# A change to a kernel

A Trainium2 kernel in raw Bass. Each change is traced through the code before it is run; then its result is given, and at the end why.

## The inputs

From the reference program:

~~~python
D_MODEL = 1024
BATCH = 1
SEQ = 256
DEPTH = 1
DEC_BATCH = 8
DEC_SEQ = 1
PAST_LEN = 256
PAGE_SIZE = 128
N_HEADS = 16
N_KV_HEADS = 8
HEAD_DIM = 64
ATT_WIDTH = N_HEADS * HEAD_DIM
KV_WIDTH = N_KV_HEADS * HEAD_DIM
Q_BLOCK = 128
FORGET_BIAS_INIT = 3.0
SSM_EXPAND = 2
D_INNER = SSM_EXPAND * D_MODEL
SSM_HEAD_DIM = 64
SSM_HEADS = D_INNER // SSM_HEAD_DIM
SSM_GROUPS = 4
D_STATE = 128
CONV_WIDTH = 4
CONV_DIM = D_INNER + 2 * SSM_GROUPS * D_STATE
SSD_CHUNK = 128
N_EXPERTS = 16
N_EXPERT_GROUPS = 4
EXPERTS_PER_GROUP = N_EXPERTS // N_EXPERT_GROUPS
TOP_K = 2
D_FF_EXPERT = D_MODEL // 2
IN_SIZES = (ATT_WIDTH, KV_WIDTH, KV_WIDTH, N_HEADS, D_INNER, CONV_DIM, SSM_HEADS, D_MODEL, D_MODEL)
IN_DIM = ATT_WIDTH + 2 * KV_WIDTH + N_HEADS + D_INNER + CONV_DIM + SSM_HEADS + 2 * D_MODEL
EPS = 1e-6
kernel_name = 'fox_ssd_gated_moe_adaln_decode_step'
~~~

The reference program's inputs, by name, type and shape:

~~~text
x_prompt: float32 [1, 256, 1024]
x_sample: float32 [8, 1, 1024]
cache_k: float32 [1, 20, 128, 8, 64]
cache_v: float32 [1, 20, 128, 8, 64]
cache_logf: float32 [1, 20, 128, 16]
state_ssm: float32 [1, 8, 32, 64, 128]
state_conv: float32 [1, 8, 3, 3072]
page_table: int32 [8, 2]
c_prompt: float32 [1, 1024]
c_sample: float32 [8, 1024]
w_mod: float32 [1, 1024, 6144]
b_mod: float32 [1, 6144]
g_norm1: float32 [1, 1024]
g_norm2: float32 [1, 1024]
w_in: float32 [1, 1024, 9264]
b_f: float32 [1, 16]
g_q: float32 [1, 64]
g_k: float32 [1, 64]
conv_w: float32 [1, 4, 3072]
conv_b: float32 [1, 3072]
dt_bias: float32 [1, 32]
a_log: float32 [1, 32]
d_skip: float32 [1, 32]
g_ssm: float32 [1, 2048]
w_pa: float32 [1, 1024, 1024]
w_pb: float32 [1, 2048, 1024]
w_o: float32 [1, 1024, 1024]
w_router: float32 [1024, 16]
b_router: float32 [16]
w_gate: float32 [1, 16, 1024, 512]
w_up: float32 [1, 16, 1024, 512]
w_down: float32 [1, 16, 512, 1024]
~~~

## The kernel

This version passes the check below. Parts that the changes do not touch are left out, as marked.

~~~python
import concourse.bass as bass
from concourse import mybir
from contextlib import ExitStack
F32 = mybir.dt.float32
BF16 = mybir.dt.bfloat16
I32 = mybir.dt.int32
ALU = mybir.AluOpType
ACT = mybir.ActivationFunctionType
AX = mybir.AxisListType
D = 1024
NP, NS = 256, 8
T = NP + NS
NC = NS + 1
KD = D // 128
NH, NKV, HD = 16, 8, 64
PAGE, NPG = 128, 2
KVW = NKV * HD
DI, SH, SG, NST = 2048, 32, 4, 128
CD = DI + 2 * SG * NST
NCB = CD // 128
NXB = DI // 128
HB = SH + NH
NE, EPG, NG, FF = 16, 4, 4, 512
EPS = 1e-6
COL_K, COL_V, COL_F = D, D + KVW, D + 2 * KVW
COL_Z = COL_F + NH
COL_X = COL_Z + DI
COL_DT = COL_X + CD
COL_G = COL_DT + SH
IN_DIM = COL_G + 2 * D
TOK = [(0, 128), (128, 128), (256, NS)]
SW = 256
SLOT = KD * SW
NSLOT = 6
NBANK = 7
BLK = 64
XW = 3 + NP + 4 * NS
XO = XW - 3
def build(nc, t):
    ctx = ExitStack()
    with ctx:
        def sb(name, shape, dt=F32):
            return ctx.enter_context(nc.sbuf_tensor(name, shape, dt))
        def sem(name):
            return ctx.enter_context(nc.semaphore(name))
# ... lines 46 to 63 left out
        thr = sb("round_limits", [1, 4])
        epsc = sb("eps_col", [128, 1])
        vec = sb("vectors", [128, 200])
        gqk = sb("qk_gain", [128, 2])
# ... lines 68 to 86 left out
        exo = sb("expanded", [128, NXB, 2 * NS + 1])
        sm2 = sb("small", [128, 64])
        fdw = sb("head_work", [HB, 3, T])
        mrow = sb("mod_rows", [128, SW])
        stT = sb("conv_states", [128, NCB, 24])
        zsS = sb("z_samples", [128, NXB, NS])
        ARENA = 14464
        ar = sb("arena", [128, ARENA])
        at = [0]
        def part(n):
            o = at[0]
            at[0] += n
            assert at[0] <= ARENA, at[0]
            return ar[:, o:o + n]
        qkT = part(12 * T).rearrange("p (c t) -> p c t", c=12)
        vtok = part(3 * KVW).rearrange("p (a f) -> p a f", a=3)
# ... lines 103 to 105 left out
        pbT = part(4 * 384)
        pb = pbT[:, 0:768].rearrange("p (s k) -> p s k", s=2)
        pT = pbT[:, 768:1536].rearrange("p (s k) -> p s k", s=2)
        vT = pbT[:, 0:4 * T].rearrange("p (c t) -> p c t", c=4)
# ... lines 110 to 140 left out
        gT = ar[:, 0:16 * T].rearrange("p (c t) -> p c t", c=16)
        mslot = [ar[:, 4224 + i * 4096:4224 + (i + 1) * 4096] for i in range(2)] + [yq[:, 0:4096]] + \
                [ring[:, i * 4096:(i + 1) * 4096] for i in range(3)]
        def blocks(a, n):
            return u[:].rearrange("p c t -> p (c t)")[:, a:a + n]
        h2tok = blocks(0, 3 * D).rearrange("p (a d) -> p a d", a=3)
        xg = blocks(3 * D, 2 * D).rearrange("p (k s) -> p k s", k=KD)
# ... lines 148 to 151 left out
        gact = ar[:, 2592:3104]
        aT = ar[:, 3104:3616].rearrange("p (k s) -> p k s", k=4)
        mr = ar[:, 4224 + 2 * 4096:ARENA]
        lgT = mr[:, 0:T]
        def rows3(o, n=NE):
            return mr[:, o:o + 3 * n].rearrange("p (a e) -> p a e", a=3)
        lg, cmb, asg, rank, prg = (rows3(264 + 48 * i) for i in range(5))
        rt = [rows3(504 + 12 * i, 4) for i in range(12)]
# ... lines 160 to 163 left out
        Y = attT
        yout = yq[:, 0:3 * D].rearrange("p (a d) -> p a d", a=3)
        banks = [ctx.enter_context(nc.psum_tensor(f"bank{i}", [128, 512], F32)) for i in range(8)]
        sbank = banks[7]
        jobs = [("cT",), ("vecs",)] + [("xt", a, f) for a in range(3) for f in range(2)]
        jobs += [("ssq", 0), ("mod", 0), ("modt", 0), ("cst", 0), ("cst", 1), ("mod", 1), ("modt", 1), ("fd",)]
# ... lines 170 to 201 left out
        for i, j in enumerate(merge):
            if i % 3 == 2 and i // 3 < NS:
                jobs += [("ssm", i // 3)]
            jobs += [j]
        jobs += [("yn",)]
        jobs += [("pb", i) for i in range(8)] + [("o", i) for i in range(8)]
        jobs += [("ssq", 1), ("lr",), ("lt",)] + [("ht", a, f) for a in range(3) for f in range(2)] + [("rk",)]
        late = [("yt", a, f) for f in range(2) for a in range(3)]
        NOBANK = {"ss", "ssm", "sc"}
# ... lines 211 to 221 left out
        def slots_of(j):
            k = j[0]
            if k == "mod":
                return [("mod", 4 * j[1] + i) for i in range(4)]
            if k in ("q", "k", "v", "xbc", "z", "g"):
                base = {"q": 0, "k": COL_K, "v": COL_V, "xbc": COL_X, "z": COL_Z, "g": COL_G}[k]
                return [("in", base + SW * (j[1] // 2))]
            if k in ("pa", "o"):
                return [(k, j[1] // 2)]
            if k == "pb":
                return [(k, j[1] // 2, 0), (k, j[1] // 2, 1)]
            return []
        loads, last_user = [], {}
        for j in jobs:
            for s in slots_of(j):
                if s not in last_user:
                    loads.append(s)
                last_user[s] = j
        narrow = range(jobs.index(("z", 0)), jobs.index(("y", 1, 7)) + 1)
        slot_at, slot_count, arrived_at, held_by, before = {}, [0] * NSLOT, {}, {}, {}
        z_over = {}
        order = list(range(NSLOT))
        for s in loads:
# ... lines 245 to 247 left out
            if user in narrow:
                order = [i for i in order if i < 4] + [4, 5]
            slot_count[r] += 16 * (4 if s[0] == "pa" else 4 if s[0] == "in" and s[1] < D else 1)
            slot_at[s], arrived_at[s] = r, slot_count[r]
            before[s] = held_by.get(r)
            if r >= 4 and user < narrow[0]:
                z_over[r] = s
            held_by[r] = s
        slot_full = [sem(f"slot_full{i}") for i in range(NSLOT)]
        def slot(s):
            r = slot_at[s]
            return ring[:, r * SLOT:(r + 1) * SLOT].rearrange("p (k n) -> p k n", k=KD)
        small_in = sem("conditions_and_vectors_landed")
        x_in = sem("x_landed")
# ... lines 262 to 335 left out
        kv_full = [sem(f"cache_page_landed{i}") for i in range(4)]
        st_full = [sem(f"state_landed{i}") for i in range(2)]
        st_out = [sem(f"state_stored{i}") for i in range(2)]
        o_fs = sem("ssm_prompt_stored")
        moe_full = [sem(f"expert_matrix_landed{i}") for i in range(6)]
        def stepper(eng, own):
            n = {}
            def link(ins, s=own):
                n[s.name] = n.get(s.name, 0) + 1
                ins.then_inc(s, 1)
                eng.wait_ge(s, n[s.name])
            return link
        def filled(eng, j):
            b, n = bank_of[j]
            eng.wait_ge(bank_filled[b], n)
            return banks[b]
        def release(eng, ins, j):
            b, n = bank_of[j]
            ins.then_inc(bank_read[b], 1)
            eng.wait_ge(bank_read[b], n)
        def read_out(eng, j):
            b, n = bank_of[j]
            eng.wait_ge(bank_read[b], n)
        wmod = t["w_mod"].rearrange("o (k p) n -> p (o k) n", p=128)
        win = t["w_in"].rearrange("o (k p) n -> p (o k) n", p=128)
        wpa = t["w_pa"].rearrange("o (m h s d) n -> (o h) s d m n", h=2, s=2, d=HD)
        wpb = t["w_pb"].rearrange("o (k p) n -> p (o k) n", p=128)
        wo = t["w_o"].rearrange("o (k p) n -> p (o k) n", p=128)
        wg = t["w_gate"].rearrange("o e (k p) n -> (o e) p k n", p=128)
        wu = t["w_up"].rearrange("o e (k p) n -> (o e) p k n", p=128)
        wdn = t["w_down"].rearrange("o e (k p) n -> (o e) p k n", p=128)
        ck = t["cache_k"].rearrange("o g k h d -> (o g) k (h d)")
        cv = t["cache_v"].rearrange("o g k h d -> (o g) k (h d)")
        clf = t["cache_logf"].rearrange("o g k h -> (o g) k h")
        st_d = t["state_ssm"].rearrange("o b (c h) p n -> (o b) (h p) c n", h=2)
        so_d = t["ssm_sample"].rearrange("o b (c h) p n -> (o b) (h p) c n", h=2)
        fs_d = t["ssm_prompt"].rearrange("o b (c h) p n -> (o b) (h p) c n", h=2)
        bc_d = t["bc_scratch"]
        block = ctx.enter_context(nc.Block())
        @block.sync
        def _(sp):
            xp = t["x_prompt"].rearrange("o q d -> (o q) d")
            sp.dma_start(xin[:, 0, :], xp[0:128, :]).then_inc(x_in, 16)
            sp.dma_start(xin[:, 1, :], xp[128:256, :]).then_inc(x_in, 16)
            sp.dma_start(xin[0:NS, 2, :], t["x_sample"].rearrange("b o d -> (b o) d")).then_inc(x_in, 16)
            sp.dma_start(wfd[:, :, 0:SH], win[:, :, COL_DT:COL_DT + SH]).then_inc(late_in, 16)
            sp.dma_start(wfd[:, :, SH:HB], win[:, :, COL_F:COL_F + NH]).then_inc(late_in, 16)
            sp.dma_start(wr[:], t["w_router"].rearrange("(k p) e -> p k e", p=128)).then_inc(late_in, 16)
            for h in range(2):
                sp.dma_start(gqk[64 * h:64 * h + 64, 0:1], t["g_q"].rearrange("o d -> d o")).then_inc(late_in, 16)
                sp.dma_start(gqk[64 * h:64 * h + 64, 1:2], t["g_k"].rearrange("o d -> d o")).then_inc(late_in, 16)
            sp.dma_start(hcol[0:SH, 0:1], t["dt_bias"].rearrange("o d -> d o")).then_inc(late_in, 16)
            sp.dma_start(hcol[SH:HB, 0:1], t["b_f"].rearrange("o d -> d o")).then_inc(late_in, 16)
            sp.dma_start(hcol[0:SH, 1:2], t["a_log"].rearrange("o d -> d o")).then_inc(late_in, 16)
            sp.dma_start(hcol[0:SH, 2:3], t["d_skip"].rearrange("o d -> d o")).then_inc(late_in, 16)
            sp.dma_start(brow[:], t["b_router"].rearrange("(d o) -> d o", o=1)).then_inc(late_in, 16)
            sp.wait_ge(small_in, 16 * 8)
            stored = 0
            def store_states(j):
                nonlocal stored
                while stored < NS and jobs.index(("ssm", stored)) < jobs.index(j):
                    sp.wait_ge(st_new, 2 * stored + 2)
                    sp.dma_start(so_d[stored], sst[stored % 2].rearrange("p (c n) -> p c n", c=NXB))\
                      .then_inc(st_out[stored % 2], 16)
                    stored += 1
            for s in loads:
                if before[s]:
                    store_states(last_user[before[s]])
                    b, use = bank_of[last_user[before[s]]]
                    sp.wait_ge(bank_filled[b], use)
                    if z_over.get(slot_at[s]) == before[s]:
                        sp.wait_ge(zg_done, NXB // 2)
                r, dst, c0 = slot_at[s], slot(s), SW * s[1]
                if s[0] == "mod":
                    sp.dma_start(dst, wmod[:, :, c0:c0 + SW]).then_inc(slot_full[r], 16)
                elif s[0] == "in" and s[1] < D:
                    for q in range(2):
                        for h in range(2):
                            o, c = HD * (2 * q + h), s[1] + HD * (2 * h + q)
                            sp.dma_start(dst[:, :, o:o + HD], win[:, :, c:c + HD]).then_inc(slot_full[r], 16)
                elif s[0] == "in":
                    sp.dma_start(dst, win[:, :, s[1]:s[1] + SW]).then_inc(slot_full[r], 16)
                elif s[0] == "o":
                    sp.dma_start(dst, wo[:, :, c0:c0 + SW]).then_inc(slot_full[r], 16)
                elif s[0] == "pb":
                    sp.dma_start(dst, wpb[:, KD * s[2]:KD * s[2] + KD, c0:c0 + SW]).then_inc(slot_full[r], 16)
                else:
                    dv = dst.rearrange("p (m s) n -> p s m n", s=2)
                    for h in range(2):
                        for q in range(2):
                            sp.dma_start(dv[64 * h:64 * h + 64, q], wpa[h, q, :, :, c0:c0 + SW])\
                              .then_inc(slot_full[r], 16)
            def experts(it, j):
                for i, w in enumerate((wg, wu, wdn)):
                    if it is not None:
                        sp.wait_ge((gate_done, up_done, down_done)[i], it * 2 + 1 if i == 2 else it + 1)
                    else:
                        if i == 0:
                            for q in range(2):
                                sp.wait_ge(st_out[q], 16 * (NS // 2))
                            sp.wait_ge(y_sq, 1)
                        bk, use = bank_of[("pb" if i == 1 else "o", 7)]
                        if i:
                            sp.wait_ge(bank_filled[bk], use)
                    for e in range(2):
                        s = 2 * i + e
                        if it is None and s == 3:
                            bk, use = bank_of[("o", 7)]
                            sp.wait_ge(bank_filled[bk], use)
                        sp.dma_start(mslot[s].rearrange("p (k n) -> p k n", k=KD if i < 2 else FF // 128),
                                     w[2 * j + e]).then_inc(moe_full[s], 16)
            store_states(("o", 7))
            experts(None, 0)
            with sp.Fori(1, NE // 2) as j:
                experts(j, j)
            sp.wait_ge(rk_ready, 1)
            rounds = sp.value_load(rounds_sb[0:1, 0:1], min_val=1, max_val=5)
            with sp.If(rounds > 1):
                with sp.Fori(1, rounds) as r:
                    with sp.Fori(0, NE // 2) as j:
                        experts(r * 8 + j, j)
            for j in late:
                a, f, (t0, n) = j[1], j[2], TOK[j[1]]
                read_out(sp, j)
                dst = t["y_prompt"].rearrange("o q d -> (o q) d")[t0:t0 + n] if a < 2 else \
                    t["y_sample"].rearrange("b o d -> (b o) d")
                sp.dma_start(dst[:, 512 * f:512 * f + 512], yout[0:n, a, 512 * f:512 * f + 512]).then_inc(o_y, 16)
            sp.wait_ge(o_y, 16 * 6)
            sp.wait_ge(o_fs, 64)
            sp.wait_ge(o_small, 16 * 5)
            sp.wait_ge(o_k, 48)
            sp.wait_ge(o_tail, 16 * 12)
        @block.gpsimd
        def _(pool):
            link = stepper(pool, pool_step)
            g = nc.gpsimd
            link(g.memset(ident[:], 0.0))
            link(g.affine_select(out=ident[:], in_=ident[:], compare_op=ALU.not_equal, fill=1.0, base=0,
                                 pattern=[[-1, 128]], channel_multiplier=1), consts)
            link(g.memset(cT[:], 0.0), consts)
            link(g.memset(onesf[:], 1.0))
            link(g.memset(epsc[:], EPS))
            link(g.memset(blk[:], 0.0))
            link(g.memset(blk[0:64, 0:64], 1.0))
            link(g.memset(blk[64:128, 64:128], 1.0), consts)
            link(g.memset(qbd[:], 0.0), qbd_zero)
            link(g.memset(ntri[:], -1.0))
            link(g.affine_select(out=ntri[:], in_=ntri[:], compare_op=ALU.is_ge, fill=0.0, base=-128,
# ... lines 484 to 511 left out
            def page(i):
                return pool.value_load(pgs[0:1, bass.ds(i, 1)], min_val=0, max_val=ck.shape[0] - 1)
            with pool.Fori(0, NS) as b:
                for q in range(NPG):
# ... lines 516 to 518 left out
            for kind, cache in enumerate((ck, cv)):
                for b in range(NS):
                    if kind == 1 or b >= 4:
                        bk, use = bank_of[("sk", b - 4, 1) if kind == 0 else ("sk", b + 4, 1) if b < 4 else ("so", 0)]
                        pool.wait_ge(bank_filled[bk], use)
                    with pool.Fori(0, NPG) as q:
# ... lines 525 to 543 left out
            def load_state(b):
                if b >= 2:
                    pool.wait_ge(st_prod, b - 1)
                pool.dma_start(bc[b % 2], bc_d[b:b + 1, :].to_broadcast([128, 2 * SG * NST]))\
                    .then_inc(bc_full[b % 2], 16)
                if b >= 2:
                    pool.wait_ge(st_out[b % 2], 16 * (b // 2))
                pool.dma_start(sst[b % 2].rearrange("p (c n) -> p c n", c=NXB), st_d[b]).then_inc(st_full[b % 2], 16)
            for b, j in enumerate((("y", 1, 7), ("fs", 3))):
                bk, use = bank_of[j]
# ... lines 554 to 571 left out
        def _(act):
# ... lines 573 to 577 left out
            o = 0
            for name, n in (("b_mod", 48), ("g_norm1", 8), ("g_norm2", 8), ("g_ssm", 16), ("conv_b", 24)):
                act.dma_start(vrow[o:o + n, 0, :], t[name].rearrange("o (k p) -> (o k) p", p=128)).then_inc(small_in, 16)
                o += n
            act.dma_start(vrow[0:96, 1, :], t["conv_w"].rearrange("o w (k p) -> (o w k) p", p=128)).then_inc(small_in, 16)
            act.dma_start(csin[0:24, :], t["state_conv"].rearrange("o b w c -> (o b w) c")).then_inc(st_in, 16)
            act.dma_start(pgs[:], t["page_table"].rearrange("(o b) g -> o (b g)", o=1)).then_inc(pt_in, 16)
            act.wait_ge(small_in, 16 * 8)
            link(fn(crow[0:NC, :], crow[0:NC, :], ACT.Silu), cond_ready)
            def shifted(i):
                for c in range(KD):
                    act.wait_ge(hs_ready, KD * i + c + 1)
                    fn(hT[:, c, 0:NP], u[:, c, 0:NP], ACT.Identity, bias=modT[:, 24 * i + c, NS:NC]).then_inc(h_ready, 1)
            def conv_silu(i):
                act.wait_ge(conv_ready, i + 1)
                link(fn(u[:, i, 0:NP], cacc[:, i % 2, 0:NP], ACT.Silu))
                link(fn(u[:, i, NP:T], cacc[:, i % 2, NP + 3:XO:4], ACT.Silu), u_ready)
            for j in jobs:
                k = j[0]
                if k == "sp":
                    conv_silu(NCB - 1)
                    act.wait_ge(ss_max, 1)
                    link(fn(ps_s, sbank[:, 0:257], ACT.Exp, bias=sm2[:, 8:9], accum_out=sm2[:, 9:10]), ss_exp)
                if k == "lt":
                    act.wait_ge(asg_ready, 1)
                    link(fn(lg, lg, ACT.Exp), rk_exp)
                ps = filled(act, j) if k in ("mod", "ssq", "q", "k", "qn", "kn", "v", "kt", "vt", "pt", "o2", "xbc",
                                             "sk", "sp", "so", "ct", "bs", "bt", "s1", "fs", "z", "g", "yp", "yn",
                                             "ht") else None
                if k == "mod":
                    release(act, fn(mrow[:], ps[:, 0:SW], ACT.Copy), j)
                elif k == "ssq":
                    act.wait_ge(consts, 3)
                    release(act, fn(rs[:, 0, :], ps[:, 0:T], ACT.Sqrt, bias=epsc[:], scale=1.0 / D), j)
                    if j[1] == 1:
                        shifted(1)
                elif k == "fd":
                    shifted(0)
                    read_out(act, j)
                    link(fn(fdw[:, 0, :], fd[:], ACT.Abs))
                    link(fn(hcol[0:SH, 1:2], hcol[0:SH, 1:2], ACT.Exp))
                    link(fn(fdw[:, 0, :], fdw[:, 0, :], ACT.Exp, scale=-1.0), fd_exp)
                    act.wait_ge(fd_sp, 1)
                    for c in range(2):
                        cols = slice(128 * c, 128 * c + 128)
                        link(fn(fdw[0:SH, 1, cols], acsT[0:SH, cols], ACT.Exp,
                                bias=acsT[0:SH, 128 * c + 127:128 * c + 128], scale=-1.0))
                    link(fn(fdw[0:SH, 2, 0:128], fdw[0:SH, 2, 0:128], ACT.Exp))
                    link(fn(ex[:, NS:2 * NS], ex[:, NS:2 * NS], ACT.Exp), fd_e)
                elif k == "ft":
                    read_out(act, j)
                    act.dma_start(t["logf_prompt"].rearrange("o b (a p) h -> p (o b a) h", p=128),
                                  lft[:, 0:2, :]).then_inc(o_small, 16)
                    act.dma_start(t["logf_sample"].rearrange("o b q h -> (o b q) h"), lft[0:NS, 2, :])\
                       .then_inc(o_small, 16)
                elif k in ("q", "k"):
                    release(act, fn(qkT[:, j[1] + (8 if k == "k" else 0), :], ps[:, 0:T], ACT.Copy), j)
                elif k in ("qn", "kn"):
                    if k == "qn":
                        act.wait_ge(qk_ready, 1 + j[1] // 4)
                    release(act, fn(rs[:, j[1] % 4, :], ps[:, 0:T], ACT.Sqrt, bias=epsc[:], scale=1.0 / HD), j)
                elif k == "v":
                    release(act, fn(vT[:, j[1], :], ps[:, 0:T], ACT.Copy), j)
                elif k in ("kt", "vt"):
                    a, (t0, n) = j[1], TOK[j[1]]
                    o, kind = (ktok[0:n, :], "k") if k == "kt" else (vtok[0:n, a, :], "v")
                    if k == "kt" and a:
                        act.wait_ge(o_k, 16 * a)
                    release(act, fn(o, ps[0:n, :], ACT.Copy), j)
                    dst = t[f"{kind}_prompt" if a < 2 else f"{kind}_sample"].rearrange("o b q h d -> (o b q) (h d)")
                    act.dma_start(dst[t0:t0 + n, :] if a < 2 else dst, o).then_inc(o_k if k == "kt" else o_small, 16)
                elif k == "s":
                    p = j[2]
                    act.wait_ge(s_max, 2 * j[1] + p + 1)
                    for q, (lo, hi) in enumerate(((0, 128), (128, 384))):
                        link(fn(pb[:, p, lo:hi], pb[:, p, lo:hi], ACT.Exp, bias=sm2[:, 4 * p + q:4 * p + q + 1],
                                accum_out=sm2[:, 4 * p + 2 + q:4 * p + 3 + q]), s_exp if q else act_step)
                elif k == "pt":
                    release(act, fn(pT[:, j[2], :], ps[:, 0:384], ACT.Copy), j)
# ... lines 657 to 694 left out
                elif k == "ab":
                    a, b = j[1], j[2]
                    if a == 1:
                        filled(act, j)
                        if b >= 2:
                            filled(act, ("y", 1, b - 2))
                        link(fn(ce[:, b % 2, :], banks[bank_of[j][0]][:], ACT.Exp), et_ready)
                    read_out(act, j)
                    link(fn(wd[:, b % 2, :], wd[:, b % 2, :], ACT.Exp), seg_exp)
                elif k == "fs":
                    i = j[1]
# ... lines 706 to 708 left out
                elif k == "z":
                    i = j[1]
                    if i == 0:
                        for w in z_over.values():
                            filled(act, last_user[w])
                    link(fn(zb[:, i, :], ps[:, 0:NP], ACT.Silu))
                    release(act, fn(zsS[:, i, :], ps[:, NP:T], ACT.Silu), j)
                elif k == "ssm":
                    b = j[1]
                    if b == 0:
                        filled(act, ("fs", 3))
                    act.wait_ge(bc_full[b % 2], 16 * (b // 2 + 1))
                    for c in range(NXB):
                        if b and c % 8 == 0:
                            act.wait_ge(st_new, 2 * b - 1 + c // 8)
                        ins = fn(bx[:, NST * c:NST * c + NST], bc[b % 2][:, NST * (c // 4):NST * (c // 4) + NST], ACT.Copy,
# ... lines 725 to 731 left out
                elif k == "yp":
                    release(act, fn(rs[:, j[1], 0:NP], ps[:, 0:NP], ACT.Sqrt, bias=epsc[:], scale=SG / DI), j)
                elif k == "yn":
                    release(act, fn(sm2[:, 32:64], ps[:, 0:32], ACT.Sqrt, bias=epsc[:], scale=SG / DI), j)
                elif k == "ht":
                    a, f, n = j[1], j[2], TOK[j[1]][1]
                    release(act, fn(h2tok[0:n, a, 512 * f:512 * f + 512], ps[0:n, :], ACT.Copy), j)
            def pair(it, t, p):
                act.wait_ge(gate_done, it + 2)
                act.wait_ge(act_ready, it + 1)
                fn(gact, banks[0][:], ACT.Silu).then_inc(silu_ready, 1)
                if p == 0:
                    act.wait_ge(selT_done, t + 2)
                    fn(selT[:, 0, :], banks[2][:, 0:T], ACT.Copy)
                    fn(selT[:, 1, :], banks[3][:, 0:T], ACT.Copy).then_inc(selT_ready, 1)
                act.wait_ge(actT_done, it + 1)
                fn(aT.rearrange("p k s -> p (k s)"), banks[4][:], ACT.Copy).then_inc(actT_ready, 1)
                for q in range(2):
                    act.wait_ge(down_done, it * 2 + (q + 2))
                    fn(outs[:, 512 * q:512 * q + 512], banks[2 + q][:], ACT.Copy).then_inc(out_ready, 1)
            act.wait_ge(rk_ready, 1)
            rounds = act.value_load(rounds_sb[0:1, 0:1], min_val=1, max_val=5)
# ... lines 754 to 761 left out
        def _(dve):
# ... lines 763 to 768 left out
            def square(c):
                v.tensor_tensor(u[:, c, :], xT[:, c, :], xT[:, c, :], ALU.mult).then_inc(sq_ready, 1)
            def normed(i):
                gv, sc, sh = norm_of[i]
                link(v.scalar_tensor_tensor(gsc[:], modT[:, sc:sc + KD, :], 1.0,
                                            vec[:, gv:gv + KD].unsqueeze(2).to_broadcast([128, KD, NC]),
                                            ALU.add, ALU.mult))
                for c in range(KD):
                    v.scalar_tensor_tensor(u[:, c, 0:NP], xT[:, c, 0:NP], gsc[:, c, NS:NC], rs[:, 0, 0:NP],
                                           ALU.mult, ALU.mult).then_inc(hs_ready, 1)
                hs = hT[:, :, NP:T]
                link(v.tensor_tensor(hs, xT[:, :, NP:T], gsc[:, :, 0:NS], ALU.mult))
                link(v.tensor_tensor(hs, hs, rs[:, 0:1, NP:T].to_broadcast([128, KD, NS]), ALU.mult))
                link(v.tensor_tensor(hs, hs, modT[:, sh:sh + KD, 0:NS], ALU.add), h_samples)
            def weigh(a, b):
                dve.wait_ge(seg_exp, 8 * a + b + 1)
                w3 = wd[:, b % 2, :].rearrange("p (h k) -> p h k", h=4)
                link(v.tensor_tensor(w3, w3, cbm[:, b // 2:b // 2 + 1, :].to_broadcast([128, 4, 128]), ALU.mult), w_ready)
            def state_sum(b):
                dve.wait_ge(st_prod, b + 1)
                link(v.tensor_reduce(yT[:, :, NP + b], prod.rearrange("p (c n) -> p c n", c=NXB), AX.X, ALU.add), st_red)
            def first_max(src, m, best, tmp):
                m3 = m.unsqueeze(2).to_broadcast([128, 3, 4])
                link(v.tensor_reduce(m, src, AX.X, ALU.max))
                link(v.tensor_tensor(best, src, m3, ALU.is_equal))
                link(v.tensor_tensor(best, best, w4[:].unsqueeze(1).to_broadcast([128, 3, 4]), ALU.mult))
                link(v.tensor_reduce(tmp, best, AX.X, ALU.max))
                link(v.tensor_tensor(best, best, tmp.unsqueeze(2).to_broadcast([128, 3, 4]), ALU.is_equal))
# ... lines 797 to 830 left out
            for j in jobs:
# ... lines 832 to 839 left out
                elif k == "modt":
                    ps, o = filled(dve, j), KD * j[1]
                    for q in range(2):
# ... lines 843 to 845 left out
                        if q:
                            release(dve, ins, j)
                        else:
                            link(ins)
                    if j[1] == 1:
                        normed(0)
                elif k == "xt":
                    ps, a, f, (t0, n) = filled(dve, j), j[1], j[2], TOK[j[1]]
                    release(dve, v.tensor_copy(xT[:, 4 * f:4 * f + 4, t0:t0 + n],
                                               ps[:, 0:4 * n].rearrange("p (q t) -> p q t", q=4)), j)
                    if a == 2 and f == 1:
                        for c in range(KD):
                            square(c)
# ... lines 859 to 868 left out
                elif k == "fd":
# ... lines 870 to 890 left out
                    for c in range(2):
# ... lines 892 to 894 left out
                        link(v.tensor_tensor_scan(acsT[SH:HB, cols], onesf[SH:HB, :], fd[SH:HB, cols],
                                                  acsT[SH:HB, 127:128] if c else 0.0, ALU.mult, ALU.add))
                    link(v.tensor_scalar(w2[0:SH, 0:128], onesf[0:SH, :], acsT[0:SH, 255:256], None, ALU.mult))
                    link(v.tensor_copy(ex[:, 0:NS], fd[0:SH, NP:T]))
# ... lines 899 to 911 left out
                elif k in ("kn", "qn"):
                    c0 = 8 if k == "kn" else 4 * (j[1] // 4)
                    base = j[1] - j[1] % 4
                    if j[1] % 4 == 0:
# ... lines 916 to 918 left out
                    elif j[1] % 4 == 3:
                        for i in range(4):
                            read_out(dve, (k, base + i))
                        link(v.reciprocal(rs[:], rs[:]))
                        col = gqk[:, 1:2] if k == "kn" else gqk[:, 0:1]
                        link(v.scalar_tensor_tensor(qkT[:, c0:c0 + 4, :], qkT[:, c0:c0 + 4, :], col, rs[:],
                                                    ALU.mult, ALU.mult), qk_ready)
# ... lines 926 to 932 left out
                elif k == "s":
                    ps, p = filled(dve, j), j[2]
                    release(dve, v.tensor_tensor(pb[:, p, :], ps[:, 0:384], cmask[:], ALU.add), j)
                    for q, (lo, hi) in enumerate(((0, 128), (128, 384))):
                        link(v.tensor_reduce(sm2[:, 4 * p + q:4 * p + q + 1], pb[:, p, lo:hi], AX.X, ALU.max, negate=True),
                             s_max if q else dve_step)
                elif k == "sc":
                    p = j[2]
                    dve.wait_ge(s_exp, 2 * j[1] + p + 1)
                    link(v.reciprocal(sm2[:, 4 * p + 2:4 * p + 4], sm2[:, 4 * p + 2:4 * p + 4]))
                    for q, (lo, hi) in enumerate(((0, 128), (128, 384))):
                        link(v.tensor_scalar(pb[:, p, lo:hi], pb[:, p, lo:hi], sm2[:, 4 * p + 2 + q:4 * p + 3 + q], None,
                                             ALU.mult), p_ready if q else dve_step)
                elif k == "xbc":
                    i, x = j[1], xa[:, j[1] % 2, :]
# ... lines 948 to 956 left out
                    for w in range(1, 4):
                        link(v.scalar_tensor_tensor(acc, x[:, w:w + XO], vec[:, 104 + 24 * w + i:105 + 24 * w + i], acc,
                                                    ALU.mult, ALU.add), conv_ready if w == 3 else dve_step)
                elif k == "sk" and j[2] == 1:
                    filled(dve, j)
                    link(v.tensor_copy(ktb[:, j[1] % 2, :, 256], qkT[:, 8:12, NP + j[1]]), kcol_ready)
                elif k == "sp":
                    dve.wait_ge(ss_done, 1)
                    link(v.tensor_reduce(sm2[:, 8:9], sbank[:, 0:257], AX.X, ALU.max, negate=True), ss_max)
                    dve.wait_ge(ss_exp, 1)
                    link(v.reciprocal(sm2[:, 9:10], sm2[:, 9:10]))
# ... lines 968 to 1023 left out
                elif k == "ssm":
                    b = j[1]
                    dve.wait_ge(st_full[b % 2], 16 * (b // 2 + 1))
                    for c in range(NXB):
                        if c % 8 == 0:
# ... lines 1029 to 1097 left out
            def select(t, q):
                dve.wait_ge(selT_done, t + 1)
                for w, m in enumerate((asg, cmb)):
                    for e in range(4):
                        for a in range(3):
                            col = bass.ds(q * 4 + e, 1)
                            ins = v.tensor_scalar(sel[:, w, a, BLK * e:BLK * e + BLK], iota[:], rank[:, a, col], m[:, a, col],
                                                  ALU.is_equal, ALU.mult)
                    ins.then_inc((sel_ready, selw_ready)[w], 1)
            def gathered(t):
                for s in range(4):
                    dve.wait_ge(gath_filled, t * 4 + (s + 1))
                    v.tensor_copy(xg[:, 2 * s:2 * s + 2, :], banks[(7, 4)[s % 2]][:].rearrange("p (k s) -> p k s", k=2))\
                        .then_inc(xg_ready, 1)
            def multiply(it):
                dve.wait_ge(silu_ready, it + 2)
                dve.wait_ge(up_done, it + 2)
                v.tensor_tensor(hact, gact, banks[1][:], ALU.mult).then_inc(act_ready, 1)
            def combined(it):
                dve.wait_ge(comb_read, it * 8 + 1)
                for c in range(KD):
                    dve.wait_ge(comb_filled, it * 8 + (c + 1))
                    v.tensor_tensor(Y[:, c, :], Y[:, c, :], banks[5 + c % 2][:, 0:T], ALU.add).then_inc(comb_read, 1)
            def four(r, q, last):
                it = r * 8 + q * 2
                multiply(it)
                if not last:
                    select(r * 4 + (q + 1), q + 1)
                multiply(it + 1)
                combined(it)
                if not last:
                    gathered(r * 4 + (q + 1))
                combined(it + 1)
# ... lines 1131 to 1147 left out
        def _(pe):
# ... lines 1149 to 1151 left out
            def start(j):
                b, n = bank_of[j]
                if n > 1:
                    pe.wait_ge(bank_read[b], n - 1)
                return banks[b]
            def done(ins, j):
                ins.then_inc(bank_filled[bank_of[j][0]], 1)
            def landed(s):
                pe.wait_ge(slot_full[slot_at[s]], arrived_at[s])
            def flip(out, x):
                k = x.shape[0]
                return tr(out, x, ident[0:k, 0:k])
            for j in jobs:
                k = j[0]
                ps = start(j) if j in bank_of else None
                if k == "cT":
                    pe.wait_ge(consts, 1)
# ... lines 1169 to 1221 left out
                elif k in ("kn", "qn"):
                    pe.wait_ge(qk_sq, 1 if k == "kn" else 2 + j[1] // 4)
                    ins = mm(ps[:, 0:T], blk[:], u[:, j[1] % 4, :], start=True, stop=True)
                elif k == "kt":
# ... lines 1226 to 1244 left out
                elif k == "pt":
                    p = j[2]
                    pe.wait_ge(p_ready, 2 * j[1] + p + 1)
                    for q in range(3):
                        ins = flip(ps[:, 128 * q:128 * q + 128], pb[:, p, 128 * q:128 * q + 128])
                elif k == "o2":
                    c = j[1]
# ... lines 1252 to 1264 left out
                elif k == "ss":
# ... lines 1266 to 1270 left out
                    for m in range(4):
                        o = 128 * (4 * b + m)
                        mm(sbank[:, 0:257], qbd[:, o:o + 128], ktb[:, b % 2, m, :], start=b == 0 and m == 0, stop=False)
                    if b == NS - 1:
                        pe.wait_ge(lf_in, 16 * NS * NPG)
# ... lines 1276 to 1286 left out
                elif k == "so":
# ... lines 1288 to 1291 left out
                    for q in range(NPG + 1):
                        for bb in range(4):
                            c = 16 * (4 * hf + bb)
                            w, x = ((psT[:, q, c:c + 32], kvr[:, bb, q, :]) if q < NPG else
                                    (pn[0:NS, c:c + 32], vtok[0:NS, 2, :]))
                            ins = mm(ps[32 * bb:32 * bb + 32, :], w, x, start=q == 0, stop=q == NPG,
# ... lines 1298 to 1354 left out
                elif k == "fs":
# ... lines 1356 to 1358 left out
                    for q in range(4):
                        c = 4 * i + q
                        for a in range(2):
                            ins = mm(ps[:, 128 * q:128 * q + 128], xe[:, a, 128 * c:128 * c + 128],
                                     btok[:, a, 128 * i:128 * i + 128], start=a == 0, stop=a == 1)
                elif k in ("ssm", "sc"):
                    continue
                elif k == "pa":
# ... lines 1367 to 1379 left out
                elif k == "yn":
                    pe.wait_ge(y_sq, 1)
                    ins = mm(ps[:, 0:32], onesf[:], sm2[:, 0:32], start=True, stop=True)
                elif k == "pb":
                    i = j[1]
                    for s in slots_of(j):
                        landed(s)
                    for c in range(NXB):
                        if i == 0 and c == 0:
                            pe.wait_ge(y_ready, SG + 1)
                        w = slot(("pb", i // 2, c // KD))[:, c % KD, 128 * (i % 2):128 * (i % 2) + 128]
                        ins = mm(ps[:, 0:T], w, yT[:, c, :], start=c == 0, stop=c == NXB - 1)
                elif k == "o":
# ... lines 1393 to 1413 left out
                elif k == "rk":
                    pe.wait_ge(asg_ready, 2)
                    for a in range(4):
                        for b in range(min(a + 1, 3)):
                            n = TOK[b][1]
                            ins = mm(ps[:, NE * a:NE * a + NE], (striu if a == b else onesb)[0:n, :], asb[0:n, b, :],
                                     start=b == 0, stop=b == min(a, 2))
                done(ins, j)
            for b in range(NBANK):
                pe.wait_ge(bank_read[b], at_moe[b])
            pe.wait_ge(rk_ready, 1)
            def gather(t):
                pe.wait_ge(sel_ready, t + 1)
                for s in range(4):
                    pe.wait_ge(xg_ready, t * 4 + (s + 1))
                    for k in range(2):
                        c = 2 * s + k
                        for a, (t0, n) in enumerate(TOK):
                            ins = mm(banks[(7, 4)[s % 2]][:, 256 * k:256 * k + 256], h2tok[0:n, a, 128 * c:128 * c + 128],
                                     sel[0:n, 0, a, :], start=a == 0, stop=a == 2)
                    ins.then_inc(gath_filled, 1)
            def gate_up(it, p):
                for i, sig in enumerate((gate_done, up_done)):
                    for e in range(2):
                        pe.wait_ge(moe_full[2 * i + e], (it + 1) * 16)
                    for c in range(KD):
                        for e in range(2):
                            w = mslot[2 * i + e].rearrange("p (k n) -> p k n", k=KD)
                            ins = mm(banks[i][BLK * e:BLK * e + BLK, :], xg[:, c, BLK * (2 * p + e):BLK * (2 * p + e + 1)],
                                     w[:, c, :], start=c == 0, stop=c == KD - 1, tile_position=(0, BLK * e))
                    ins.then_inc(sig, 1)
            def down(it):
                pe.wait_ge(act_ready, it + 2)
                for q in range(4):
                    ins = flip(banks[4][:, 128 * q:128 * q + 128], hact[:, 128 * q:128 * q + 128])
                ins.then_inc(actT_done, 1)
                for e in range(2):
                    pe.wait_ge(moe_full[4 + e], (it + 1) * 16)
                pe.wait_ge(actT_ready, it + 1)
                for q in range(2):
                    for c in range(4):
                        for e in range(2):
                            r = slice(BLK * e, BLK * e + BLK)
                            w = mslot[4 + e].rearrange("p (k n) -> p k n", k=4)
                            ins = mm(banks[2 + q][r, :], aT[:, c, r], w[:, c, 512 * q:512 * q + 512], start=c == 0,
                                     stop=c == 3, tile_position=(0, BLK * e))
                    ins.then_inc(down_done, 1)
            def combine(it, p):
                for c in range(KD):
                    if c % 4 == 0:
                        pe.wait_ge(out_ready, it * 2 + (c // 4 + 1))
                    pe.wait_ge(comb_read, it * 8 + max(c, 1))
                    mm(banks[5 + c % 2][:, 0:T], outs[:, 128 * c:128 * c + 128], selT[:, p, :], start=True, stop=True)\
                        .then_inc(comb_filled, 1)
            def four(r, q, last):
                t, it = r * 4 + q, r * 8 + q * 2
                pe.wait_ge(xg_ready, t * 4 + 6)
                gate_up(it, 0)
                pe.wait_ge(selw_ready, t + 1)
                for p in range(2):
                    for a, (t0, n) in enumerate(TOK):
                        ins = flip(banks[2 + p][:, t0:t0 + n], sel[0:n, 1, a, 128 * p:128 * p + 128])
                ins.then_inc(selT_done, 1)
                pe.wait_ge(selT_ready, t + 1)
                down(it)
                gate_up(it + 1, 1)
                combine(it, 0)
                down(it + 1)
                if not last:
                    gather(t + 1)
                combine(it + 1, 1)
            rounds = pe.value_load(rounds_sb[0:1, 0:1], min_val=1, max_val=5)
            with pe.Fori(0, rounds) as r:
                gather(r * 4)
                with pe.Fori(0, NE // 4 - 1) as q:
                    four(r, q, False)
                four(r, NE // 4 - 1, True)
            for j in late:
                a, f, (t0, n) = j[1], j[2], TOK[j[1]]
                pe.wait_ge(yfin, 4 * f + 5)
                ps = start(j)
# ... lines 1495 to 1497 left out
OUTS = [("y_prompt", (1, NP, D)), ("y_sample", (NS, 1, D)), ("k_prompt", (1, 1, NP, NKV, HD)),
# ... lines 1499 to 1501 left out
def kernel(**inputs):
# ... lines 1503 to 1507 left out
    for name, x in inputs.items():
        a = np.ascontiguousarray(x)
        arrays["in_" + name] = a
        t[name] = nc.dram_tensor("in_" + name, a.shape, mybir.dt.from_np(a.dtype), kind="ExternalInput").ap()
    for name, shape in OUTS:
        t[name] = nc.dram_tensor("out_" + name, shape, F32, kind="ExternalOutput").ap()
    t["bc_scratch"] = nc.dram_tensor("bc_scratch", (NS, 2 * SG * NST), F32, kind="Internal").ap()
    build(nc, t)
    r = run_bass_kernel_spmd(nc, [arrays], core_ids=[0])
    return tuple(r.results[0]["out_" + name] for name, _ in OUTS)
~~~

## The check

Each version is built for the chip and then run in the instruction-level simulator with its race detector on. The run must end, and the outputs must be finite and agree with the reference within bounds. A version can fail by a data race, a semaphore race, a deadlock, NaN or inf, wrong values, a read of memory that it has not written, or a refusal by the build. The simulator fills memory that was never written with NaN and refuses most reads of bytes that still belong to an earlier tile. The race detector takes semaphore waits and drains, with what follows from them, as order. Queue order serves between TensorE's matmuls and transposes, except in the row-tile case below; on another engine it does not order a compute instruction's write after an earlier compute instruction's read, whatever the distance. It also counts as data races, when nothing orders them, two engines on one PSUM bank and 32-partition quadrant, reads included; two matmuls from different row tiles of one tiling mode into one bank and quadrant; and two Pool instructions in which different Q7 cores both read or both write the same 16 partitions, the cores being counted from each operand's start partition. A wait on an engine's compute instruction covers its earlier compute instructions. Most reads of SBUF or PSUM bytes last written under another tensor's name are refused, padding included.

## Change 1, to the kernel above

~~~diff
--- before.py
+++ after.py
@@ -371,6 +371,8 @@
         so_d = t["ssm_sample"].rearrange("o b (c h) p n -> (o b) (h p) c n", h=2)
         fs_d = t["ssm_prompt"].rearrange("o b (c h) p n -> (o b) (h p) c n", h=2)
         bc_d = t["bc_scratch"]
+        def down_slot(q):
+            return mslot[4 + q].rearrange("p (e k n) -> p e k n", e=2, k=FF // 128)
         block = ctx.enter_context(nc.Block())
         @block.sync
         def _(sp):
@@ -399,6 +401,9 @@
                       .then_inc(st_out[stored % 2], 16)
                     stored += 1
             for s in loads:
+                if s == ("pb", 0, 0):
+                    for i in range(2):
+                        sp.wait_ge(st_full[i], 16 * (NS // 2))
                 if before[s]:
                     store_states(last_user[before[s]])
                     b, use = bank_of[last_user[before[s]]]
@@ -442,8 +447,13 @@
                         if it is None and s == 3:
                             bk, use = bank_of[("o", 7)]
                             sp.wait_ge(bank_filled[bk], use)
-                        sp.dma_start(mslot[s].rearrange("p (k n) -> p k n", k=KD if i < 2 else FF // 128),
-                                     w[2 * j + e]).then_inc(moe_full[s], 16)
+                        if i < 2:
+                            sp.dma_start(mslot[s].rearrange("p (k n) -> p k n", k=KD), w[2 * j + e])\
+                              .then_inc(moe_full[s], 16)
+                        else:
+                            for x in range(2):
+                                sp.dma_start(down_slot(e)[:, x], w[2 * j + x][:, :, 512 * e:512 * e + 512])\
+                                  .then_inc(moe_full[s], 16)
             store_states(("o", 7))
             experts(None, 0)
             with sp.Fori(1, NE // 2) as j:
@@ -611,6 +621,7 @@
                     release(act, fn(rs[:, 0, :], ps[:, 0:T], ACT.Sqrt, bias=epsc[:], scale=1.0 / D), j)
                     if j[1] == 1:
                         shifted(1)
+                        link(fn(sm2[:, 24:25], epsc[:], ACT.Exp))
                 elif k == "fd":
                     shifted(0)
                     read_out(act, j)
@@ -1447,15 +1458,13 @@
                 for q in range(4):
                     ins = flip(banks[4][:, 128 * q:128 * q + 128], hact[:, 128 * q:128 * q + 128])
                 ins.then_inc(actT_done, 1)
-                for e in range(2):
-                    pe.wait_ge(moe_full[4 + e], (it + 1) * 16)
                 pe.wait_ge(actT_ready, it + 1)
                 for q in range(2):
+                    pe.wait_ge(moe_full[4 + q], (it + 1) * 32)
                     for c in range(4):
                         for e in range(2):
                             r = slice(BLK * e, BLK * e + BLK)
-                            w = mslot[4 + e].rearrange("p (k n) -> p k n", k=4)
-                            ins = mm(banks[2 + q][r, :], aT[:, c, r], w[:, c, 512 * q:512 * q + 512], start=c == 0,
+                            ins = mm(banks[2 + q][r, :], aT[:, c, r], down_slot(q)[:, e, c, :], start=c == 0,
                                      stop=c == 3, tile_position=(0, BLK * e))
                     ins.then_inc(down_done, 1)
             def combine(it, p):
~~~

### Trace

1. The hunks, in order.
 - `down_slot(q)`: a new view of `mslot[4 + q]` as [128, e=2, k=4, n=512].
 - SP load loop: at `("pb", 0, 0)` a wait on `st_full[0]` and `st_full[1]` for 16 * 4 = 64, ahead of `store_states`.
 - `experts`: gate and up loads are unchanged; the down load becomes two DMAs per slot, each adding 16 to `moe_full[4 + e]`.
 - ACT at `("ssq", 1)`: an extra Exp of `epsc` into `sm2[:, 24:25]`.
 - PE `down`: the waits on `moe_full[4 + e]` for (it+1)*16 go; a wait on `moe_full[4 + q]` for (it+1)*32 enters the q loop; the moving operand becomes `down_slot(q)[:, e, c, :]`.

2. `down_slot` shapes. `mslot[4]` is `ring[:, 4096:8192]` and `mslot[5]` is `ring[:, 8192:12288]`; 2 * 4 * 512 = 4096, so the view fills the slot. The DMA destination `down_slot(e)[:, x]` is [128, 4, 512]. The source `w[2 * j + x][:, :, 512 * e:512 * e + 512]` is [128, 4, 1024] cut to [128, 4, 512]. Partitions stay in dim 0, and n is contiguous in 2 KiB runs. The same two ring regions are written as before.

3. Are the right weights read? Half q of expert x, chunk k, lands at `mslot[4+q]`, offset (x*4 + k)*512. PE reads `down_slot(q)[:, e, c, :]` against `aT[:, c, r]`, with r the columns of expert e: expert e, chunk c, columns 512q onward. That equals the former `w[:, c, 512 * q:512 * q + 512]` of expert e. The operand is [128, 512], one bank of output. Values agree.

4. Can a count of 32 be met by the wrong DMAs? For it=0 each of `moe_full[4]` and `moe_full[5]` gets 2 * 16 = 32, and PE waits for 32. The next load waits `down_done` >= it*2 + 1, which is 3 for it=1. ACT's `down_done` wait of it*2 + (q + 2), 2 for the first half, implies a count that starts at 1, so 3 means both halves of `down(0)` are done. Both 32s were consumed by then, and the second trip reaches 64 with PE waiting for 64. The last trip of round 0 (it=7) waits for 256. The Trainium skill's DMA page warns of two DMAs in flight sharing one semaphore; here the wait is for the full sum, and no later trip's increment can overlap.

5. Does the moved wait leave a read uncovered? q=0 reads only `mslot[4]` after `moe_full[4]`; q=1 reads only `mslot[5]` after `moe_full[5]`. The first load still waits for `("o", 7)` to be filled, so the last matmul reading the ring slots has finished. Banks 2 and 3 keep their `selT_ready` and `out_ready` protection, since `actT_ready` and the waits in `combine` remain. This part closes.

6. The added Exp. `epsc` was memset on Pool under `consts`, and `act.wait_ge(consts, 3)` stands in the same branch. Column 24 lies in `sm2[:, 0:32]`, which PE reads in `("yn",)`. The jobs run yn, pb, o, `("ssq", 1)`, and ACT has waited for the bank of `("ssq", 1)`, so PE's earlier `yn` matmul and the DVE writes behind `y_sq` are covered. The result is about 1.0 and finite; `link` waits for it on ACT's own counter.

7. The new SP wait. Who raises `st_full`? `pool.dma_start(sst[b % 2]..., st_d[b]).then_inc(st_full[b % 2], 16)` in `load_state(b)`. For 64 on both, all eight states must have been loaded, b=6 and b=7 included. Before its load, `load_state` executes `pool.wait_ge(st_out[b % 2], 16 * (b // 2))` for b >= 2:
 - b=2 and b=3 need 16: states 0 and 1 stored.
 - b=4 and b=5 need 32: states 2 and 3 stored.
 - b=6 needs `st_out[0]` >= 48: states 0, 2, 4 stored.
 - b=7 needs `st_out[1]` >= 48: states 1, 3, 5 stored.

8. Who raises `st_out`? Only SP, in `store_states`. So is every store up to state 5 issued before SP reaches `("pb", 0, 0)`? In the loop the new wait comes before `store_states(last_user[before[s]])` of the same load. The stores already issued are those allowed by earlier loads: `jobs.index(("ssm", stored)) < jobs.index(j)`, with j the last user of the slot's former holder, several loads back.

9. Positions. The job loop inserts `("ssm", i // 3)` just before merge item i when i % 3 == 2, so ssm 4 is before item 14 and ssm 5 before item 17. The list `merge` and the choice of r are partly left out. The printed job kinds point to 16 `g` jobs (2D/128) and 8 `pa` jobs, 12 loads of two jobs each. With triples of these kinds, the loads come at items 0-2, 6-8, 12-14 and 18-20.

10. The last load before `("pb", 0, 0)` is then at about item 20. If the six slots are taken in turn, its slot was held six loads earlier by a load whose last user is at about item 11. `store_states` there admits ssm b with 3b+2 <= 11, states 0 to 3. If all `g` came first and then all `pa`, the last load at item 22 would replace one last used at item 11, giving the same four stores. With only four slots in turn the last user would be near item 15, admitting states 0 to 4, and state 5 would still be missing.

11. Follow it. SP has issued stores 0 to 3 and stands at `sp.wait_ge(st_full[0], 64)`. Pool has loaded states 0 to 5, so `st_full[0]` is 48. `load_state(6)` waits for `st_out[0]` >= 48, but stores 0 and 2 give 32. Store 4 sits behind SP's own wait. Neither side can move, whatever the timing. In the former code SP reached the `store_states` calls of the pb and o loads, and the last `store_states(("o", 7))`, with no such wait ahead of them.

12. Could another issuer store the states? `st_out` appears with an increment only in `store_states` in the printed lines, and Pool's wait on it guards reuse of the two `sst` buffers. The new wait asks for the eighth load, while two buffers require the sixth store first.

13. Weighing. The down-weight relayout, its 32 counts and the Exp are sound. The throttle at `("pb", 0, 0)` makes SP wait on loads that need SP's own later stores. The uncertainty is the unprinted merge order and choice of r, and every layout tried leaves store 4 or 5 unissued. The forecast is a hang at that wait.

Verdict before the run: it deadlocks (chance of passing: 10 in 100).

### Result

The version deadlocked.

~~~text
DeadlockException: Deadlock detected!
simulate(): machine quiescent with 10 timeline(s) still parked — deadlock:
  Core 0: PL waits for SP, SP waits for PL.
  The program has branches, so an instruction said to be still to come may never run.
  Core 0: PL is stuck at I-1188 (DMACopy, kernel.py:561): state_stored1 (Sem204) is 32 and must be >= 48. SP I-229 (DMACopy, kernel.py:400) would add 16, but comes 1 instruction after I-228, where SP is stuck; 1 more instruction would add to it.
  Core 0: SP is stuck at I-228 (EventSemaphore, just before kernel.py:400): state_landed1 (Sem202) is 48 and must be >= 64. PL I-1188 (DMACopy, kernel.py:561) would add 16, but PL is stuck at it.
  Core 0: PE is stuck at I-6880 (Matmult, kernel.py:1393): y_samples_squared (Sem159) is 0 and must be >= 1. DVE I-3883 (TensorReduce, kernel.py:1056) would add 1, but comes 24 instructions after I-3851, where DVE is stuck.
  Core 0: ACT is stuck at I-2323 (Activation, kernel.py:746): bank_filled4 (Sem104) is 35 and must be >= 36. PE I-6880 (Matmult, kernel.py:1393) would add 1, but PE is stuck at it; 4 more instructions would add to it.
  Core 0: DVE is stuck at I-3851 (EventSemaphore, just before kernel.py:1042): state_landed1 (Sem202) is 48 and must be >= 64. PL I-1188 (DMACopy, kernel.py:561) would add 16, but PL is stuck at it.
~~~

## Trying a fix

Step 11 found this wait cycle, here one pair later: SP I-228 needs state_landed1 64, has 48; PL I-1188 needs state_stored1 48, has 32. SP's I-229 is the missing store 5. The repair must issue stores through 5 before the throttle; naming ("ssm", 6) does so without relying on slot order.

~~~diff
--- before.py
+++ after.py
@@ -403,4 +403,5 @@
             for s in loads:
                 if s == ("pb", 0, 0):
+                    store_states(("ssm", 6))
                     for i in range(2):
                         sp.wait_ge(st_full[i], 16 * (NS // 2))
~~~

The call issues states 0 to 5, so each st_out can reach 48, Pool can load states 6 and 7, and both st_full waits can reach 64. The stored counter prevents repeats. Its st_new wait needs work through state 5, which the message shows DVE has passed. The remaining risk is a fault hidden behind the hang, in the relaid down weights or the extra Exp; the trace's checks make that unlikely. Chance of passing: 90 in 100.

The patched version passed the check.

The run confirms the cure in the simulator; the patched version was not run on a chip. "one pair later" is false: it is one state later, in the same pair 6 and 7. "The call issues states 0 to 5" is false too: stores 0 to 4 were out, so it issues store 5, which was next on SP anyway. The patch moves store 5 ahead of the throttle, which stays. No run tested the down relayout or the Exp alone.

## Why change 1 failed

The deciding rule comes from the code and the message: an engine that waits on a semaphore cannot issue the later instruction that the other side needs. Before the change SP had no wait on `st_full`, so its stores always came to free the two `sst` buffers. The Trainium skill's hang page lists unsatisfiable semaphore waits among kernel-level hangs, so a chip would hang too (not run).

The trace in hindsight. The forecast was right. Steps 7 and 8 decided it: eight loads need store 5, which only SP issues.

Step 11 is false in "SP has issued stores 0 to 3 and stands at `sp.wait_ge(st_full[0], 64)`": SP had issued stores 0 to 4 and was stuck on `state_landed1`. Its "`st_full[0]` is 48" is false as well, since SP had passed that wait, so it was 64. "`load_state(6)` waits" is false: Pool stood at the load of state 7, with `state_stored1` at 32. So "Pool has loaded states 0 to 5", "stores 0 and 2 give 32" and "Store 4 sits behind SP's own wait" are false too: Pool had loaded states 0 to 6, store 4 had landed, and store 5 sat behind the wait.

Steps 9 and 10 rested on the left-out `merge` and slot choice. Step 10's main case, "states 0 to 3", is not what ran; its side case, "admitting states 0 to 4", gives the stores that the message bears out. The pass of the patched version settles the doubts about the down slots, the 32 counts and the added Exp for the simulator only.

To carry over. When a wait is added to a queue that also issues stores freeing a small ring of buffers, count which stores that queue has issued before the wait and check that the awaited loads need none of the later ones.
